# A change to a kernel

A Trainium2 kernel in Tile for eight cores. Each change is traced through the code before it is run; then its result is given, and at the end why.

## The inputs

From the reference program:

~~~python
D_MODEL = 2048
BATCH = 1
SEQ = 256
DEPTH = 2
HEAD_DIM = 128
ATTN_WIDTH = D_MODEL // 2
N_Q_HEADS = ATTN_WIDTH // HEAD_DIM
N_KV_HEADS = max(1, N_Q_HEADS // 4)
GQA_GROUP = N_Q_HEADS // N_KV_HEADS
KV_WIDTH = N_KV_HEADS * HEAD_DIM
WINDOW = 128
BLOCK = 128
GMLP_WIDTH = D_MODEL - ATTN_WIDTH
GMLP_HEAD_DIM = 128
N_GMLP_HEADS = GMLP_WIDTH // GMLP_HEAD_DIM
CHUNK = 128
IN_WIDTH = ATTN_WIDTH + 2 * KV_WIDTH + 2 * GMLP_WIDTH
D_FF = 5632
CONV_WIDTH = 3
ROPE_THETA = 10000.0
EPS = 1e-6
MASK_VALUE = -1e30
kernel_name = "hybrid_window_gqa_sgu_convffn_encoder"
_drawn_inputs = setup_float32
def setup_float32(seed: int = 0) -> dict:
    key = jax.random.key(0)
    ks = jax.random.split(key, 20)
    f32 = jnp.float32
    nrm = lambda k, shape, scale: jax.random.normal(k, shape, f32) * scale
    res_scale = (2.0 * DEPTH) ** -0.5
    return {
        "x": jax.random.normal(ks[0], (BATCH, SEQ, D_MODEL), f32),
        "norm1_g": 1.0 + nrm(ks[1], (DEPTH, D_MODEL), 0.02),
        "w_in": nrm(ks[2], (DEPTH, D_MODEL, IN_WIDTH), D_MODEL ** -0.5),
        "q_norm_g": 1.0 + nrm(ks[3], (DEPTH, HEAD_DIM), 0.02),
        "k_norm_g": 1.0 + nrm(ks[4], (DEPTH, HEAD_DIM), 0.02),
        "sink": nrm(ks[5], (DEPTH, N_Q_HEADS), 0.5),
        "sgu_ln_g": 1.0 + nrm(ks[6], (DEPTH, GMLP_WIDTH), 0.02),
        "sgu_ln_b": nrm(ks[7], (DEPTH, GMLP_WIDTH), 0.02),
        "w_s": nrm(ks[8], (DEPTH, N_GMLP_HEADS, CHUNK, CHUNK), 0.5 * CHUNK ** -0.5),
        "b_s": 1.0 + nrm(ks[9], (DEPTH, N_GMLP_HEADS, CHUNK), 0.02),
        "attn_out_g": 1.0 + nrm(ks[10], (DEPTH, ATTN_WIDTH), 0.02),
        "sgu_out_g": 1.0 + nrm(ks[11], (DEPTH, GMLP_WIDTH), 0.02),
        "w_o": nrm(ks[12], (DEPTH, D_MODEL, D_MODEL), D_MODEL ** -0.5 * res_scale),
        "norm2_g": 1.0 + nrm(ks[13], (DEPTH, D_MODEL), 0.02),
        "w_up": nrm(ks[14], (DEPTH, D_MODEL, 2 * D_FF), D_MODEL ** -0.5),
        "conv_w": nrm(ks[15], (DEPTH, CONV_WIDTH, 2 * D_FF), CONV_WIDTH ** -0.5),
        "conv_b": nrm(ks[16], (DEPTH, 2 * D_FF), 0.01),
        "w_down": nrm(ks[17], (DEPTH, D_FF, D_MODEL), D_FF ** -0.5 * res_scale),
    }
def setup_float32(seed=0):
    import zlib
    import numpy as np
    out = dict(_drawn_inputs(seed))
    spreads = {}
    factors = {'norm1_g': 3.239,
     'q_norm_g': 8.0,
     'k_norm_g': 8.0,
     'sink': 8.0,
     'sgu_ln_g': 8.0,
     'sgu_ln_b': 8.0,
     'b_s': 7.399,
     'attn_out_g': 6.052,
     'sgu_out_g': 6.297,
     'norm2_g': 5.563,
     'conv_b': 8.0}
    for name, (base, spread) in spreads.items():
        noise = np.random.default_rng([zlib.crc32(name.encode()), seed]).standard_normal(out[name].shape)
        drawn = base * np.exp(spread * noise) if base else spread * noise
        out[name] = __import__('jax').numpy.asarray(drawn.astype(out[name].dtype))
    for name, factor in factors.items():
        out[name] = (out[name] * factor).astype(out[name].dtype)
    return out
def setup_inputs():
    return {k: jnp.asarray(v).astype(jnp.bfloat16) for k, v in setup_float32(0).items()}
~~~

## The kernel

This version passes the check below. Parts that the changes do not touch are left out, as marked.

~~~python
import contextlib
import numpy as np
import ml_dtypes
import concourse.bass as bass
import concourse.tile as tile
from concourse import mybir
BF = mybir.dt.bfloat16
HF = mybir.dt.float16
F32 = mybir.dt.float32
AF = mybir.ActivationFunctionType
OP = mybir.AluOpType
AX = mybir.AxisListType
GROUPS = [list(range(8))]
EPS = 1e-6
ALL = ("core_a", "core_b", "hbm")
WINDOW = 3
D, S, DEPTH, HD, FF, FSH = 2048, 256, 2, 128, 5632, 704
# ... lines 18 to 30 left out
def _tables():
# ... lines 32 to 35 left out
    ss = np.concatenate([-s, s], 1)
    tab = np.stack([cc, ss], 1).reshape(2, 128, 2, HD).transpose(1, 2, 0, 3)
# ... lines 38 to 44 left out
class _Plan:
# ... lines 46 to 51 left out
    def op(self, eng, dur, fn, r=(), w=(), banks=(), lat=None, at=0, aset=None, dma=0):
        i = len(self.ops)
        deps = {}
        def add(j, strict=True):
            if j is not None and j != i:
                deps[j] = deps.get(j, False) or strict
        for k in r:
            add(self.writer.get(k))
        for k in w:
            add(self.writer.get(k))
            for j in self.readers.get(k, ()):
                add(j)
        for b in banks:
            for j in b["prev"]:
                add(j)
            if eng == "T" and b["pe"] is not None:
                add(b["pe"], False)
            if eng == "T":
                b["pe"] = i
            b["ops"].append(i)
        for k in r:
            self.readers.setdefault(k, []).append(i)
        for k in w:
            self.writer[k] = i
            self.readers[k] = []
        self.ops.append((eng, dur, fn, deps, self.AFTER[eng] if lat is None else lat, at, aset, dma, self.boost))
        return i
    def bank(self, n):
        b = {"prev": list(self.tenant[n]["ops"]) if n in self.tenant else [], "pe": None, "ops": []}
        if n in self.tenant and not b["prev"]:
            b["prev"] = self.tenant[n]["prev"]
        self.tenant[n] = b
        return b
    def emit(self):
# ... lines 86 to 102 left out
        while len(order) < n:
# ... lines 104 to 114 left out
            eng, dur, fn, deps, lat, _, need, dma, _ = self.ops[i]
# ... lines 116 to 133 left out
def kernel(tc, ins, outs):
    E = mybir.EngineType
    with contextlib.ExitStack() as st:
        st.enter_context(tc.manual_schedule(engines={E.PE, E.Pool, E.SP, E.DVE, E.Activation}))
        _Kernel(tc, ins, outs, st).run()
class _Kernel:
    def __init__(self, tc, ins, outs, st):
        self.tc, self.ins, self.outs, self.nc = tc, ins, outs, tc.nc
        nc = tc.nc
        self.V, self.A, self.T, self.G, self.Q = nc.vector, nc.scalar, nc.tensor, nc.gpsimd, nc.sync
        self.pid = nc.partition_id()
        self.cst = st.enter_context(tc.tile_pool(name="cst", bufs=1))
        self.wp = st.enter_context(tc.tile_pool(name="w", bufs=1))
        self.wk = st.enter_context(tc.tile_pool(name="wk", bufs=1))
        self.ps = st.enter_context(tc.tile_pool(name="ps", bufs=1, space=bass.MemoryType.PSUM))
        self.recent = []
        self.P = _Plan()
# ... lines 151 to 158 stand in the diff
        return self.P.op("A", dur, lambda: self.A.activation(*a, **k), r, w, banks, aset=aset)
    def mm(self, dur, r, w, fn, banks, at=0):
        return self.P.op("T", dur, fn, r, w, banks, at=at)
    def tiny(self, name, n=1):
        return self.cst.tile([128, n], F32, name=name, tag=name)
    def load(self, out, in_):
        return self.Q.dma_start(out=out, in_=in_)
    def dep(self, inst, on):
        self.tc.add_manual_dep(inst.ins, on.ins.name,
                               mybir.DependencyInfo(mybir.DependencyClass.Sync, mybir.DependencyReason.DATA),
                               reason="pace the weight stream")
    def weight(self, out, in_, paced=True):
        d = self.load(out, in_)
# ... lines 172 to 175 left out
    def win_pieces(self, l):
        pid = self.pid
        t = self.wp.tile([128, 16, 448], BF, name="win", tag="win")
        src = self.ins["w_in"][l].rearrange("(k p) c -> p k c", p=128)
# ... lines 180 to 185 left out
    def wo_pieces(self, l):
        t = self.wp.tile([128, 16, 256], BF, name="wo", tag="wo")
        src = self.ins["w_o"][l].rearrange("(k p) c -> p k c", p=128)
        return t, [(t[:, k:k + 4, :], src[:, k:k + 4, :]) for k in (8, 12, 0, 4)]
    def wu_pieces(self, l):
        pid = self.pid
        t = self.wp.tile([128, 16, 1408], BF, name="wu", tag="wu", bufs=2)
        src = self.ins["w_up"][l].rearrange("(k p) c -> p k c", p=128)
# ... lines 194 to 202 left out
    def wd_pieces(self, l):
        t = self.wd_tile()
        src = self.ins["w_down"][l]
        return t, [(t[:n, m, :], src[m * 128:m * 128 + n, :]) for m, n in enumerate((128, 128, 128, 128, 128, 64))]
    def start(self):
        nc, cst, V, T, A, G, P = self.nc, self.cst, self.V, self.T, self.A, self.G, self.P
        ins, pid = self.ins, self.pid
        f_np, b_np = _tables()
        f_d, b_d = nc.inline_tensor(f_np, name="tab_f"), nc.inline_tensor(b_np, name="tab_b")
        xin = self.wd_tile()[:, 0:2, :]
        tf = cst.tile([128, 128], F32, name="tf")
        tab = cst.tile([128, 512], F32, name="tab")
        tb = cst.tile([128, 128], BF, name="tb")
        mask = cst.tile([128, 512], BF, name="mask")
        rowa = cst.tile([18, 128], BF, name="rowa")
        self.load(tb[:], b_d[:, 0:128])
        self.load(rowa[0:16, :], ins["norm1_g"][0:1, :].rearrange("l (a c) -> (l a) c", a=16))
        self.load(rowa[16:18, :], ins["norm1_g"][1:2, bass.ds(pid * 256, 256)].rearrange("l (a c) -> (l a) c", a=2))
        for b in range(2):
            self.load(xin[:, b, :], ins["x"][0, b * 128:b * 128 + 128, :])
# ... lines 223 to 241 stand in the diff
        self.load(rows[6:8, :], ins["sgu_out_g"][:, :])
# ... lines 243 to 248 stand in the diff
        for p in pw[10:]:
            self.weight(*p)
        self.idf, self.idb, self.mask = tf[:], tb[:], mask[:]
        self.tab = tab[:].rearrange("p (t b d) -> p t b d", t=2, b=2)
        self.gqk = gqk
        self.nhalf = cst.tile([128, 1], F32, name="nhalf")
        self.onef = cst.tile([128, 128], F32, name="onef")
        self.oneb = cst.tile([128, 1], BF, name="oneb")
        self.idh = cst.tile([128, 128], HF, name="idh")
        P.op("G", 100, lambda: (G.memset(self.nhalf[:], -0.5), G.memset(self.onef[:], 1.0), G.memset(self.oneb[:], 1.0)),
             w=["ones"])
        P.op("G", 230, lambda: G.tensor_copy(self.idh[:], self.idb), w=["idh"], at=3000)
        self.veca = cst.tile([128, 18], F32, name="veca")
        pv, bk = self.bank(7, [128, 18], BF)
        self.mm(100, [], ["pv"], lambda: T.transpose(pv[:], rowa[:], self.idb[0:18, 0:18]), [bk], at=4000)
        self.v(80, ["pv"], ["veca"], "tensor_copy", self.veca[:], pv[:], banks=[bk])
        n1 = {}
        for b in range(2):
# ... lines 267 to 273 stand in the diff
                    for i in range(4):
                        T.transpose(p[:, i, :], xin[:, b, (4 * q + i) * 128:(4 * q + i) * 128 + 128], self.idb)
                self.mm(400, [], [f"xp{b}{q}"], tr, [bk], at=4500 + 1600 * b)
                dst = self.xga[b][:, 2 * q:2 * q + 2, :].rearrange("p r (j t) -> p (r j) t", j=2)
                if (b, q) != (1, 3):
                    self.v(600, [f"xp{b}{q}", "veca"], [f"xga{b}{q}"], "tensor_tensor", out=dst, in0=p[:],
                           in1=self.veca[:, 4 * q:4 * q + 4].unsqueeze(2).to_broadcast([128, 4, 128]), op=OP.mult, banks=[bk])
                else:
                    def ev(dst=dst, p=p, q=q):
                        for i in range(4):
# ... lines 284 to 290 stand in the diff
        self.v(80, ["pv2"], ["vec"], "tensor_copy", self.vec[:], pv2[:], banks=[bk])
        self.wst = cst.tile([128, 2, 128], BF, name="wst")
        pw_, bk = self.bank(6, [128, 2, 128], BF)
        def trw():
            for l in range(DEPTH):
                T.transpose(pw_[:, l, :], wsn[:, l, :], self.idb)
# ... lines 297 to 311 stand in the diff
        rows = cst.tile([80, 128], BF, name="rowc")
        tail = cst.tile([8, 128], BF, name="rowt")
        cw, cb = ins["conv_w"], ins["conv_b"]
        cwh = cw.rearrange("l t (h f) -> h (l t) f", h=2)
        cbh = cb.rearrange("l (h f) -> h l f", h=2)
        for h in range(2):
            self.load(rows[h * 30:h * 30 + 30, :], cwh[h, :, bass.ds(pid * FSH, 640)].rearrange("x (m c) -> x m c", m=5))
            self.load(rows[60 + h * 10:70 + h * 10, :], cbh[h, :, bass.ds(pid * FSH, 640)].rearrange("l (m c) -> l m c", m=5))
            self.load(tail[0:6, h * 64:h * 64 + 64], cwh[h, :, bass.ds(pid * FSH + 640, 64)])
            self.load(tail[6:8, h * 64:h * 64 + 64], cbh[h, :, bass.ds(pid * FSH + 640, 64)])
        self._rowc, self._rowt = rows, tail
    def ffn_params(self):
        self.vecc = self.cst.tile([128, 88], F32, name="vecc")
        pv, bk = self.bank(0, [128, 88], BF)
        def tr():
            self.T.transpose(pv[:, 0:80], self._rowc[:], self.idb[:80, :80])
            self.T.transpose(pv[:, 80:88], self._rowt[:], self.idb[:8, :8])
        self.mm(200, [], ["pvc"], tr, [bk], at=34000)
# ... lines 330 to 335 stand in the diff
            row = []
            for b in range(2):
# ... lines 338 to 346 stand in the diff
        if t < 3:
            i = 80 + 3 * l + t if m == 10 else (m // 5) * 30 + l * 15 + t * 5 + m % 5
        else:
            i = 86 + l if m == 10 else 60 + (m // 5) * 10 + l * 5 + m % 5
        return self.vecc[:, i:i + 1]
    def rsqrt(self, t, key):
        self.P.op("G", 505, lambda: self.G.tensor_tensor(out=t, in0=t, in1=self.nhalf[:], op=OP.pow), ["ones"], [key])
    def rms_from(self, parts, key, width, name):
        ms, r = self.tiny(name + "m"), self.tiny(name)
        if parts.shape[-1] > 1:
            self.v(80, [key], [name + "m"], "tensor_reduce", out=ms[:], in_=parts, axis=AX.X, op=OP.add)
            parts, key = ms[:], name + "m"
        self.v(70, [key], [name + "m"], "tensor_scalar", out=ms[:], in0=parts, scalar1=1.0 / width, scalar2=EPS, op0=OP.mult, op1=OP.add)
        self.P.op("G", 505, lambda: self.G.tensor_tensor(out=r[:], in0=ms[:], in1=self.nhalf[:], op=OP.pow), [name + "m", "ones"], [name])
# ... lines 361 to 370 left out
    def send(self, us, r, pairs, pattern=None):
        n = self.col["sem"]
        self.col["sem"] += 1
        def go():
            cc = self.cc[1]
            how = {"rearrange": pattern} if pattern else {"repeat": "R p f -> S p R f"}
            inc = sum(cc.remote_dma_broadcast_einops(d, s_, remote_sem=cc.sems[n], **how) for d, s_, _ in pairs)
            cc.wait_inc(cc.sems[n], inc, acquire=[d for d, _, _ in pairs])
        self.P.op("G", 60 * len(pairs), go, [*r, "col"], [k for _, _, k in pairs], lat=740 + us, dma=us)
    def send_x(self, b, srcs, gain, gk, xg, xk):
        xs = self.wk.tile([128, 2, 128], HF, name=f"xs{b}", tag=f"xs{b}")
        (a0, k0, b0), (a1, k1, b1) = srcs
        self.act(200, [k0, gk], [f"xs{b}0"], xs[:, 0, :], a0, AF.Copy, scale=gain(0), banks=[b0])
# ... lines 384 to 395 stand in the diff
        self.lng = [cst.tile([128, 8, 2], F32, name=f"lng{b}") for b in range(2)]
        self.kvg = [cst.tile([128, 8, 64], HF, name=f"kvg{b}") for b in range(2)]
        self.mss = [[cst.tile([128, 8, 1], F32, name=f"mss{i}{b}") for b in range(2)] for i in range(2)]
        ds = [cst.tile([128, 2048], BF, name=f"dsend{b}") for b in range(2)]
        self.dsend = [d[:].rearrange("p (j s c) -> p j s c", j=2, s=8) for d in ds]
        self.xgb = [d[:].bitcast(HF).rearrange("p (r c) -> p r c", r=8) for d in ds]
        dr = [[cst.tile([128, 8, 128], BF, name=f"drecv{b}{j}") for j in range(2)] for b in range(2)]
        self.drecv = dr
        self.mg = [[dr[i][b][:].bitcast(HF) for b in range(2)] for i in range(2)]
        self.xres = [cst.tile([128, 256], F32, name=f"xres{b}") for b in range(2)]
        ap = lambda ts: [t[:] for t in ts]
        kv_outs = ap(self.kvg) + ap(self.lng)
# ... lines 408 to 414 left out
        win, n1 = self.start()
# ... lines 416 to 437 left out
    def seg(self, l, win, b, pt, bk, name, c0, c1, parts, at=0, step=0):
        per = 16 // parts
        for i in range(parts):
            def go(ks=range(i * per, i * per + per)):
                for k in ks:
                    self.T.matmul(pt[:, c0:c1], self.xga[b][:, k // 2, (k % 2) * 128:(k % 2) * 128 + 128], win[:, k, c0:c1],
                                  start=(k == 0), stop=(k == 15))
            qs = sorted({k // 4 for k in range(i * per, i * per + per)})
            self.mm(per * max(40, (c1 - c0) * 0.52), [f"xga{b}{q}" for q in qs], [f"{name}"], go, [bk], at=(at + step * i) if at else 0)
    def mixer_in(self, l, win, n1):
        P, wk = self.P, self.wk
        first = l == 0
        self.kh = wk.tile([128, 256], HF, name="kh", tag="kh")
# ... lines 451 to 457 stand in the diff
                    self.seg(l, win, b, *pts[b], f"pt{b}{n}", c0, c1, parts, at[n], 1500)
        else:
            for b in range(2):
                self.seg(l, win, b, *pts[b], f"pt{b}kv", 0, 64, 1)
                self.seg(l, win, b, *pts[b], f"pt{b}g", 64, 320, 4)
                self.seg(l, win, b, *pts[b], f"pt{b}q", 320, 448, 2)
        self.g, self.qt, self.rq, self.nrq, self.vt = {}, {}, {}, {}, {}
        for b in range(2):
            pt, bk = pts[b]
            r1, r1k = n1[b][1], f"n1{b}"
            gvk, guk = (f"pt{b}gv", f"pt{b}gu") if first else (f"pt{b}g", f"pt{b}g")
            kvs = wk.tile([128, 64], HF, name=f"kvs{b}", tag=f"kvs{b}")
            self.v(135, [f"pt{b}kv", r1k], [f"kvs{b}"], "tensor_scalar", out=kvs[:], in0=pt[:, 0:64], scalar1=r1[:], scalar2=None,
                   op0=OP.mult, banks=[bk])
            self.send(364, [f"kvs{b}"], [(self.kvg[b][:], kvs[:], f"kvg{b}")])
# ... lines 473 to 483 stand in the diff
            t = wk.tile([128, 258], F32, name=f"k{b}", tag=f"hb1{b}")
# ... lines 485 to 505 stand in the diff
            qk = [f"pt{b}q"]
# ... lines 507 to 519 stand in the diff
            self.v(70, [f"rq{b}"], [f"nrq{b}"], "tensor_scalar", out=nrq[:], in0=rq[:], scalar1=-1.0, scalar2=None, op0=OP.mult)
            self.rq[b], self.nrq[b] = rq, nrq
    def split_t(self, n, src, key, hi, lo, hk, lk):
        p, bk = self.bank(n, [128, 128])
        self.mm(230, [key], [hk + "p"], lambda: self.T.transpose(p[:], src, self.idf), [bk])
        self.act(160, [hk + "p"], [hk], hi, p[:], AF.Copy, banks=[bk])
        self.v(200, [hk + "p", hk], [lk], "tensor_tensor", out=lo, in0=p[:], in1=hi, op=OP.subtract, banks=[bk])
    def mixer_out(self, l, wo):
# ... lines 528 to 533 stand in the diff
            def score(b=b, sc=sc, qh=qh, ql=ql):
                T.matmul(sc[:], self.idb, self.mask[:, b * 256:b * 256 + 256], start=True, stop=False)
                T.matmul(sc[:], qh[:], kh[:], start=False, stop=False)
                T.matmul(sc[:], qh[:], kl[:], start=False, stop=False)
                T.matmul(sc[:], ql[:], kh[:], start=False, stop=True)
            self.mm(560, ["kh0", "kh1", "kl0", "kl1", f"qh{b}", f"ql{b}"], [f"sc{b}"], score, [bk])
            mx, nm, es, den = sm(f"mx{b}"), sm(f"nm{b}"), sm(f"es{b}"), sm(f"den{b}")
            self.v(330, [f"sc{b}"], [f"mx{b}"], "tensor_reduce", out=mx[:], in_=sc[:], axis=AX.X, op=OP.max, banks=[bk])
            self.v(70, [f"mx{b}", f"nrq{b}", "nsk"], [f"nm{b}"], "tensor_scalar", out=nm[:], in0=mx[:], scalar1=self.nrq[b][:],
                   scalar2=self.nsk[:, l:l + 1], op0=OP.mult, op1=OP.min)
            pb = wk.tile([128, 256], HF, name=f"pb{b}", tag=f"pb{b}")
            self.act(190, [f"nm{b}", "sk", "gu0", "gu1"], [f"es{b}"], es[:], nm[:], AF.Exp, bias=self.sk[:, l:l + 1], aset="exp")
# ... lines 546 to 550 left out
            self.v(163, [f"den{b}", "idh"], [f"dd{b}"], "tensor_scalar", out=dd[:], in0=self.idh[:], scalar1=den[:], scalar2=None, op0=OP.mult)
# ... lines 552 to 555 left out
            self.mm(200, [f"pb{b}", f"dd{b}"], [f"pp{b}"], tr, [bk])
            pts = [wk.tile([128, 128], HF, name=f"pts{b}{kb}", tag=f"pts{b}{kb}") for kb in range(2)]
            self.v(200, [f"pp{b}"], [f"pts{b}0"], "tensor_copy", pts[0][:], pp[:, 0, :], banks=[bk])
            self.act(160, [f"pp{b}"], [f"pts{b}1"], pts[1][:], pp[:, 1, :], AF.Copy, banks=[bk])
            at, bk = self.bank(6 + b, [128, 128])
            def pv(at=at, pts=pts):
                for kb in range(2):
                    T.matmul(at[:], vt[kb][:], pts[kb][:], start=(kb == 0), stop=(kb == 1))
            self.mm(200, [f"pts{b}0", f"pts{b}1", "vt0", "vt1"], [f"at{b}"], pv, [bk])
            sq = wk.tile([128, 128], BF, name=f"sq{b}", tag=f"sq{b}")
            self.act(160, [f"at{b}"], [f"sq{b}"], sq[:], at[:], AF.Square, banks=[bk])
            ma = wk.tile([128, 128], HF, name=f"ma{b}", tag=f"ma{b}")
# ... lines 568 to 610 stand in the diff
                        T.matmul(po[:, i, :], self.mg[i][b][:, r, :], wo[:, i * 8 + r, :], start=(r == 0), stop=(r == 7))
                self.mm(1200, [f"dr{i}{b}"], [f"po{b}{i}"], half, [bk])
# ... lines 613 to 622 stand in the diff
            self.send_x(b, [(p[:, j, :], f"xt{b}{j}", bk) for j in range(2)], gain, "vec", self.xgb, f"ds{b}")
            self.send_ss(b, self.ssb, f"ssb{b}")
            r2[b] = self.rms_from(self.ssb[b][:].rearrange("p r o -> p (r o)"), f"ssb{b}", D, f"n2{b}")[1]
        return r2
    def up(self, l, wu, r2):
        T, wk = self.T, self.wk
        hs = self.hs = wk.tile([128, 6, 256], BF, name="hs", tag="hs")
        self.order = ORDER = (0, 1, 2, 3, 5, 4)
        def cols(m, h):
            if m == 5:
                return 896
            return (h * 256 + m * 128) if m < 2 else (512 + h * 512 + (m - 2) * 128)
# ... lines 635 to 641 stand in the diff
        self.act(270, ["rbp"], ["rb"], rb[:], pb[:], AF.Copy, banks=[bk])
        for n, m in enumerate(ORDER):
            nt = 2 if m < 5 else 1
            pu, bk = self.bank((4, 5, 6, 7, 2, 3)[n], [128, 2, 256])
            for b in range(2):
                for h in range(nt):
                    for part in range(2):
                        def go(pu=pu, b=b, h=h, m=m, part=part):
                            for k in range(part * 8, part * 8 + 8):
                                T.matmul(pu[:, h, b * 128:b * 128 + 128], wu[:, k, cols(m, h):cols(m, h) + 128],
                                         self.xgb[b][:, k // 2, (k % 2) * 128:(k % 2) * 128 + 128], start=(k == 0), stop=(k == 15))
                        self.mm(530, [f"ds{b}"], [f"pu{m}{h}"], go, [bk])
# ... lines 654 to 669 left out
            sk = f"sl{n % 2}"
# ... lines 671 to 679 left out
    def down_half(self, wd, b, j, n):
        T = self.T
        ms, hs = list(self.order), self.hs
        wj = wd[:].rearrange("p m (s j c) -> p m j s c", s=8, j=2)
        keys = []
        tiles = [self.bank(n + c, [128, 512]) for c in range(2)]
        for group in (ms[:4], ms[4:5], ms[5:]):
            for c in range(2):
                pd, bk = tiles[c]
                def go(group=group, c=c, pd=pd):
# ... lines 690 to 694 left out
        for c in range(2):
            pd, bk = tiles[c]
            dst = self.dsend[b][:, j, 4 * c:4 * c + 4, :].rearrange("p s f -> p (s f)")
            k = f"dsx{b}{j}{c}"
            keys.append(k)
            if c:
                self.act(480, [f"pd{b}{j}{c}"], [k, f"ds{b}"], dst, pd[:], AF.Copy, banks=[bk])
            else:
                self.v(600, [f"pd{b}{j}{c}"], [k, f"ds{b}"], "tensor_copy", dst, pd[:], banks=[bk])
        self.send(728, keys + [f"ds{b}"], [(self.drecv[b][j][:], self.dsend[b][:, j], f"dr{b}{j}")], "R P S F -> S P R F")
    def fold(self, b, j, n, out, key):
        p, bk = self.bank(n, [128, 128])
        def go():
# ... lines 708 to 714 stand in the diff
        gain = lambda j: self.veca[:, 16 + j:17 + j]
        for i, (b, j, n) in enumerate(((0, 0, 4), (0, 1, 6), (1, 0, 2), (1, 1, 4))):
            self.down_half(wd, b, j, n)
        n1 = {}
        for b in range(2):
            srcs = []
            for j in range(2):
                p, bk = self.bank(j, [128, 128])
                def go(p=p, b=b, j=j):
# ... lines 724 to 730 stand in the diff
            self.act(200, [k0, "veca"], [f"xs{b}0"], xs[:, 0, :], a0, AF.Copy, scale=gain(0), banks=[b0])
            self.v(200, [k1, "veca"], [f"xs{b}1"], "tensor_scalar", out=xs[:, 1, :], in0=a1, scalar1=gain(1), scalar2=None, op0=OP.mult,
                   banks=[b1])
# ... lines 734 to 740 stand in the diff
    def send_multi(self, us, r, dst, src, keys):
        self.send(us, r, [(dst, src, keys[0])])
        i = len(self.P.ops) - 1
        deps = self.P.ops[i][3]
        for k in keys[1:]:
            for j in [self.P.writer.get(k), *self.P.readers.get(k, ())]:
                if j is not None and j != i:
                    deps[j] = True
            self.P.writer[k] = i
            self.P.readers[k] = []
    def down_last(self, l, wd):
        og = [t[:].bitcast(BF) for t in self.xga]
# ... lines 753 to 762 left out
~~~

## The check

Each version is built for the chip and then run in the instruction-level simulator with its race detector on. The run must end, and the outputs must be finite and agree with the reference within bounds. A version can fail by a data race, a semaphore race, a deadlock, NaN or inf, wrong values, a read of memory that it has not written, or a refusal by the build. The simulator fills memory that was never written with NaN and refuses most reads of bytes that still belong to an earlier tile. Tile gives a tile its slot at its first write; tiles of one tag take their slots in the order in which the code first writes them, while other ready work may be reordered; a deadlock over slots is found when the kernel is built. The race detector takes semaphore waits and drains, with what follows from them, as order. Queue order serves between TensorE's matmuls and transposes, except in the row-tile case below; on another engine it does not order a compute instruction's write after an earlier compute instruction's read, whatever the distance. It also counts as data races, when nothing orders them, two engines on one PSUM bank and 32-partition quadrant, reads included; two matmuls from different row tiles of one tiling mode into one bank and quadrant; and two Pool instructions in which different Q7 cores both read or both write the same 16 partitions, the cores being counted from each operand's start partition. A wait on an engine's compute instruction covers its earlier compute instructions. Most reads of SBUF or PSUM bytes last written under another tensor's name are refused, padding included.

## Change 1, to the kernel above

~~~diff
--- before.py
+++ after.py
@@ -151,8 +151,8 @@
         self.cc = None
     def bank(self, n, shape, dt=F32):
         return self.ps.tile(shape, dt, name=f"bank{n}", tag=f"bank{n}"), self.P.bank(n)
-    def v(self, dur, r, w, name, *a, banks=(), **k):
-        return self.P.op("V", dur, lambda: getattr(self.V, name)(*a, **k), r, w, banks)
+    def v(self, dur, r, w, name, *a, banks=(), at=0, **k):
+        return self.P.op("V", dur, lambda: getattr(self.V, name)(*a, **k), r, w, banks, at=at)
     def act(self, dur, r, w, *a, banks=(), aset=None, **k):
         if k.get("accum_out") is not None:
             dur += 93
@@ -223,19 +223,15 @@
         win, pw = self.win_pieces(0)
         for p in pw[0:2]:
             self.weight(*p, paced=False)
+        self.load(tab[:], f_d[:, 128:640])
+        gqk = cst.tile([128, 2, 2, 128], BF, name="gqk")
+        for i, n in enumerate(("k_norm_g", "q_norm_g")):
+            self.load(gqk[:, 1 - i], ins[n][:, :].unsqueeze(0).to_broadcast([128, 2, 128]))
+        self.load(tf[:], f_d[:, 0:128])
         for p in pw[2:6]:
             self.weight(*p)
-        gqk = cst.tile([128, 2, 2, 128], BF, name="gqk")
-        for i, n in enumerate(("q_norm_g", "k_norm_g")):
-            self.load(gqk[:, i], ins[n][:, :].unsqueeze(0).to_broadcast([128, 2, 128]))
-        self.load(tab[:], f_d[:, 128:640])
-        self.load(tf[:], f_d[:, 0:128])
         wsn = cst.tile([128, 2, 128], BF, name="wsn")
         self.load(wsn[:], ins["w_s"][:, 0].rearrange("l p q -> p l q"))
-        self.lgb = cst.tile([128, 2, 128], BF, name="lgb")
-        self.load(self.lgb[:], ins["sgu_ln_g"][:, :].unsqueeze(0).to_broadcast([128, 2, 128]))
-        lbb = cst.tile([128, 2, 128], BF, name="lbb")
-        self.load(lbb[:], ins["sgu_ln_b"][:, :].unsqueeze(0).to_broadcast([128, 2, 128]))
         rows = cst.tile([10, 128], BF, name="rows")
         self.load(rows[0:4, :], ins["norm2_g"][:, :].rearrange("l (a c) -> (l a) c", a=2))
         self.load(rows[4:6, :], ins["attn_out_g"][:, :])
@@ -243,6 +239,10 @@
         self.load(rows[8:10, :], ins["b_s"][:, 0, :])
         for p in pw[6:10]:
             self.weight(*p)
+        self.lgb = cst.tile([128, 2, 128], BF, name="lgb")
+        self.load(self.lgb[:], ins["sgu_ln_g"][:, :].unsqueeze(0).to_broadcast([128, 2, 128]))
+        lbb = cst.tile([128, 2, 128], BF, name="lbb")
+        self.load(lbb[:], ins["sgu_ln_b"][:, :].unsqueeze(0).to_broadcast([128, 2, 128]))
         skb = cst.tile([128, 2], BF, name="skb")
         self.load(skb[:], ins["sink"][:, :].rearrange("l o -> o l").to_broadcast([128, 2]))
         self.load(mask[:], b_d[:, 128:640])
@@ -267,7 +267,7 @@
             ss = self.tiny(f"ss0{b}")
             junk = self.wk.tile([128, 2048], BF, name="junk0", tag="hs")
             P.op("A", 1900, lambda b=b, ss=ss, junk=junk: A.activation(junk[:], xin[:, b, :], AF.Square, accum_out=ss[:]),
-                 w=["junk0", f"ss0{b}"], at=5000 + 1600 * b)
+                 w=[f"ss0{b}"], at=5000 + 1600 * b)
             for q in range(4):
                 p, bk = self.bank((b * 4 + q) % 7, [128, 4, 128], BF)
                 def tr(p=p, b=b, q=q):
@@ -284,7 +284,7 @@
                             A.activation(dst[:, i, :], p[:, i, :], AF.Copy, scale=self.veca[:, 4 * q + i:4 * q + i + 1])
                     P.op("A", 1000, ev, [f"xp{b}{q}", "veca"], [f"xga{b}{q}"], [bk])
             n1[b] = self.rms_from(ss[:], f"ss0{b}", D, f"n1{b}")
-            P.op("G", 340, lambda b=b: G.tensor_copy(self.xres[b][:], xin[:, b, bass.ds(pid * 256, 256)]), w=[f"xres{b}"], at=9000)
+            P.op("G", 340, lambda b=b: G.tensor_copy(self.xres[b][:], xin[:, b, bass.ds(pid * 256, 256)]), w=[f"xres{b}0", f"xres{b}128"], at=9000)
         self.vec = cst.tile([128, 10], F32, name="vec")
         pv2, bk = self.bank(7, [128, 10], BF)
         self.mm(100, [], ["pv2"], lambda: T.transpose(pv2[:], rows[:], self.idb[:10, :10]), [bk], at=17500)
@@ -297,15 +297,15 @@
         self.mm(200, [], ["pw"], trw, [bk], at=17500)
         self.v(200, ["pw"], ["wst"], "tensor_copy", self.wst[:], pw_[:], banks=[bk])
         rs = self.tiny("rs", 2)
-        self.v(335, [], ["rs"], "tensor_reduce", out=rs[:], in_=wsn[:], axis=AX.X, op=OP.add)
+        self.v(335, [], ["rs"], "tensor_reduce", out=rs[:], in_=wsn[:], axis=AX.X, op=OP.add, at=17500)
         self.cct = cst.tile([128, 2, 128], F32, name="cct")
         for l in range(DEPTH):
-            self.v(260, ["rs", "vec"], ["cct"], "tensor_scalar", out=self.cct[:, l, :], in0=lbb[:, l, :], scalar1=rs[:, l:l + 1],
-                   scalar2=self.vec[:, 8 + l:9 + l], op0=OP.mult, op1=OP.add)
+            self.v(260, ["rs", "vec"], [f"cct{l}"], "tensor_scalar", out=self.cct[:, l, :], in0=lbb[:, l, :], scalar1=rs[:, l:l + 1],
+                   scalar2=self.vec[:, 8 + l:9 + l], op0=OP.mult, op1=OP.add, at=20000)
         self.sk = self.tiny("sk", 2)
         self.nsk = self.tiny("nsk", 2)
-        self.v(70, [], ["sk"], "tensor_copy", self.sk[:], skb[:])
-        self.v(70, [], ["nsk"], "tensor_scalar", out=self.nsk[:], in0=skb[:], scalar1=-1.0, scalar2=None, op0=OP.mult)
+        self.v(70, [], ["sk"], "tensor_copy", self.sk[:], skb[:], at=20000)
+        self.v(70, [], ["nsk"], "tensor_scalar", out=self.nsk[:], in0=skb[:], scalar1=-1.0, scalar2=None, op0=OP.mult, at=20000)
         return win, n1
     def load_ffn_params(self):
         cst, ins, pid = self.cst, self.ins, self.pid
@@ -330,6 +330,7 @@
         self.v(120, ["pvc"], ["vecc"], "tensor_copy", self.vecc[:], pv[:], banks=[bk])
     def rope_tables(self, l):
         tab = self.tab
+        at = 11500 if l == 0 else 0
         self.tabs = []
         for i in (1, 0):
             g = self.gqk[:, i, l, :]
@@ -338,9 +339,9 @@
                 k = f"rope{i}{b}"
                 tcs = self.cst.tile([128, 128], F32, name=f"tc{i}{b}", tag=f"tc{i}{b}")
                 tsn = self.cst.tile([128, 128], F32, name=f"ts{i}{b}", tag=f"ts{i}{b}")
-                self.v(200, [], [k + "c"], "tensor_tensor", out=tcs[:], in0=tab[:, 0, b, :], in1=g, op=OP.mult)
-                self.v(135, [], [k + "s"], "tensor_tensor", out=tsn[:, 0:64], in0=tab[:, 1, b, 0:64], in1=g[:, 64:128], op=OP.mult)
-                self.v(135, [], [k + "s"], "tensor_tensor", out=tsn[:, 64:128], in0=tab[:, 1, b, 64:128], in1=g[:, 0:64], op=OP.mult)
+                self.v(200, [], [k + "c"], "tensor_tensor", out=tcs[:], in0=tab[:, 0, b, :], in1=g, op=OP.mult, at=at)
+                self.v(135, [], [k + "s0"], "tensor_tensor", out=tsn[:, 0:64], in0=tab[:, 1, b, 0:64], in1=g[:, 64:128], op=OP.mult, at=at)
+                self.v(135, [], [k + "s1"], "tensor_tensor", out=tsn[:, 64:128], in0=tab[:, 1, b, 64:128], in1=g[:, 0:64], op=OP.mult, at=at)
                 row.append((tcs, tsn))
             self.tabs.insert(0, row)
     def cw(self, l, t, m):
@@ -384,12 +385,13 @@
         self.v(200, [k1, gk], [f"xs{b}1"], "tensor_scalar", out=xs[:, 1, :], in0=a1, scalar1=gain(1), scalar2=None, op0=OP.mult, banks=[b1])
         self.send(1456, [f"xs{b}0", f"xs{b}1"], [(xg[b], xs[:].rearrange("p j t -> p (j t)"), xk)])
     def send_ss(self, b, dst, key):
-        junk = self.wk.tile([128, 256], BF, name="junk", tag="junk")
+        junk = self.junk
         ss = self.tiny(f"ss{b}")
-        self.act(310, [f"xres{b}"], [f"ss{b}", "junk"], junk[:], self.xres[b][:], AF.Square, accum_out=ss[:])
+        self.act(310, [f"xres{b}0", f"xres{b}128"], [f"ss{b}"], junk[:], self.xres[b][:], AF.Square, accum_out=ss[:])
         self.send(20, [f"ss{b}"], [(dst[b][:], ss[:], key)])
     def run(self):
         nc, tc, cst, P = self.nc, self.tc, self.cst, self.P
+        self.junk = cst.tile([128, 256], BF, name="junk")
         self.xga = [cst.tile([128, 8, 256], HF, name=f"xga{b}") for b in range(2)]
         self.ssa = [cst.tile([128, 8, 1], F32, name=f"ssa{b}") for b in range(2)]
         self.ssb = [cst.tile([128, 8, 1], F32, name=f"ssb{b}") for b in range(2)]
@@ -451,7 +453,7 @@
         self.kl = wk.tile([128, 256], HF, name="kl", tag="kl")
         pts = [self.bank(4 + b, [128, 448]) for b in range(2)]
         segs = (("kv", 0, 64, 1), ("gv", 64, 192, 2), ("gu", 192, 320, 2), ("q", 320, 448, 2))
-        at = {"kv": 9500, "gv": 11500, "gu": 14500, "q": 18000}
+        at = {"kv": 9000, "gv": 12500, "gu": 16500, "q": 20000}
         if first:
             for n, c0, c1, parts in segs:
                 for b in range(2):
@@ -473,11 +475,11 @@
             g = wk.tile([128, 258], F32, name=f"gate{b}", tag=f"ac0{b}")
             self.g[b] = g
             lns = self.tiny(f"lns{b}", 2)
-            self.act(200, [gvk, r1k], [f"gv{b}", f"lns{b}"], g[:, 0:128], pt[:, 64:192], AF.Gelu_apprx_tanh, scale=r1[:],
+            self.act(200, [gvk, r1k], [f"gv{b}", f"lns{b}a"], g[:, 0:128], pt[:, 64:192], AF.Gelu_apprx_tanh, scale=r1[:],
                      accum_out=lns[:, 0:1], banks=[bk], aset="gelu")
-            junk = wk.tile([128, 128], BF, name="junk2", tag="junk2")
-            self.act(200, [f"gv{b}"], [f"lns{b}", "junk2"], junk[:], g[:, 0:128], AF.Square, accum_out=lns[:, 1:2])
-            self.send(23, [f"lns{b}"], [(self.lng[b][:], lns[:], f"lng{b}")])
+            junk = self.junk
+            self.act(200, [f"gv{b}"], [f"lns{b}"], junk[:, 0:128], g[:, 0:128], AF.Square, accum_out=lns[:, 1:2])
+            self.send(23, [f"lns{b}a", f"lns{b}"], [(self.lng[b][:], lns[:], f"lng{b}")])
             self.act(250, [guk, r1k], [f"gu{b}"], g[:, 128:256], pt[:, 192:320], AF.Gelu_apprx_tanh, scale=r1[:], banks=[bk], aset="gelu")
             kvh = (self.pid // 4) * 2
             half = lambda i, n=1, b=b, kvh=kvh: self.kvg[b][:, bass.ds(kvh + i, n), :].rearrange("p h c -> p (h c)")
@@ -485,21 +487,21 @@
             dst, tmp = t[:, 0:128], t[:, 128:256]
             ssk, rk = self.tiny(f"ssk{b}"), self.tiny(f"rk{b}")
             kk = [f"kvg{b}"]
-            self.act(200, kk, [f"ssk{b}", "junk2"], junk[:], half(0, 2), AF.Square, accum_out=ssk[:])
+            self.act(200, kk, [f"ssk{b}"], junk[:, 0:128], half(0, 2), AF.Square, accum_out=ssk[:])
             tcs, tsn = self.tabs[1][b]
             self.v(200, kk + [f"rope1{b}c"], [f"k{b}d"], "tensor_tensor", out=dst, in0=half(0, 2), in1=tcs[:], op=OP.mult)
             for h in range(2):
                 s = slice(h * 64, h * 64 + 64)
-                self.v(135, kk + [f"rope1{b}s"], [f"k{b}t"], "tensor_tensor", out=tmp[:, s], in0=half(1 - h), in1=tsn[:, s], op=OP.mult)
+                self.v(135, kk + [f"rope1{b}s{h}"], [f"k{b}t{h}"], "tensor_tensor", out=tmp[:, s], in0=half(1 - h), in1=tsn[:, s], op=OP.mult)
             self.v(70, [f"ssk{b}"], [f"rk{b}"], "tensor_scalar", out=rk[:], in0=ssk[:], scalar1=EPS * HD, scalar2=None, op0=OP.add)
             self.rsqrt(rk[:], f"rk{b}")
-            self.v(200, [f"k{b}t"], [f"k{b}d"], "tensor_tensor", out=dst, in0=dst, in1=tmp, op=OP.add)
+            self.v(200, [f"k{b}t0", f"k{b}t1"], [f"k{b}d"], "tensor_tensor", out=dst, in0=dst, in1=tmp, op=OP.add)
             self.vt[b] = wk.tile([128, 128], HF, name=f"vt{b}", tag=f"vt{b}")
             self.act(160, kk, [f"vt{b}"], self.vt[b][:], half(4, 2), AF.Copy)
-            self.v(195, [f"k{b}d", f"rk{b}"], [f"k{b}t"], "tensor_scalar", out=tmp, in0=dst, scalar1=rk[:], scalar2=float(HD) ** 0.5,
+            self.v(195, [f"k{b}d", f"rk{b}"], [f"k{b}t0", f"k{b}t1"], "tensor_scalar", out=tmp, in0=dst, scalar1=rk[:], scalar2=float(HD) ** 0.5,
                    op0=OP.mult, op1=OP.mult)
             s = slice(b * 128, b * 128 + 128)
-            self.split_t(b, tmp, f"k{b}t", self.kh[:, s], self.kl[:, s], f"kh{b}", f"kl{b}")
+            self.split_t(b, tmp, f"k{b}t0", self.kh[:, s], self.kl[:, s], f"kh{b}", f"kl{b}")
             t = wk.tile([128, 258], F32, name=f"q{b}", tag=f"hb0{b}")
             src, dst, tmp = pt[:, 320:448], t[:, 0:128], t[:, 128:256]
             tcs, tsn = self.tabs[0][b]
@@ -507,13 +509,13 @@
             self.v(200, qk + [f"rope0{b}c"], [f"q{b}d"], "tensor_tensor", out=dst, in0=src, in1=tcs[:], op=OP.mult, banks=[bk])
             for h in range(2):
                 s = slice(h * 64, h * 64 + 64)
-                self.v(135, qk + [f"rope0{b}s"], [f"q{b}t"], "tensor_tensor", out=tmp[:, s], in0=src[:, 64 - h * 64:128 - h * 64],
+                self.v(135, qk + [f"rope0{b}s{h}"], [f"q{b}t{h}"], "tensor_tensor", out=tmp[:, s], in0=src[:, 64 - h * 64:128 - h * 64],
                        in1=tsn[:, s], op=OP.mult, banks=[bk])
-            self.v(200, [f"q{b}t"], [f"q{b}d"], "tensor_tensor", out=dst, in0=dst, in1=tmp, op=OP.add)
+            self.v(200, [f"q{b}t0", f"q{b}t1"], [f"q{b}d"], "tensor_tensor", out=dst, in0=dst, in1=tmp, op=OP.add)
             self.qt[b] = [wk.tile([128, 128], HF, name=f"q{n}{b}", tag=f"q{n}{b}") for n in "hl"]
             self.split_t(2 + b, dst, f"q{b}d", self.qt[b][0][:], self.qt[b][1][:], f"qh{b}", f"ql{b}")
             ssq, rq, nrq = self.tiny(f"ssq{b}"), self.tiny(f"rq{b}"), self.tiny(f"nrq{b}")
-            self.act(200, qk, [f"ssq{b}", "junk2"], junk[:], src, AF.Square, accum_out=ssq[:], banks=[bk])
+            self.act(200, qk, [f"ssq{b}"], junk[:, 0:128], src, AF.Square, accum_out=ssq[:], banks=[bk])
             self.v(70, [f"ssq{b}", f"n1{b}m"], [f"rq{b}"], "scalar_tensor_tensor", out=rq[:], in0=n1[b][0][:], scalar=EPS * HD, in1=ssq[:],
                    op0=OP.mult, op1=OP.add)
             self.rsqrt(rq[:], f"rq{b}")
@@ -528,6 +530,34 @@
         T, wk, P = self.T, self.wk, self.P
         sm = self.tiny
         kh, kl, vt, g = self.kh, self.kl, self.vt, self.g
+        for b in range(2):
+            mv, mu2 = sm(f"mv{b}", 2), sm(f"mu{b}")
+            k = f"mu{b}"
+            self.v(85, [f"lng{b}"], [f"mv{b}"], "tensor_reduce", out=mv[:], in_=self.lng[b][:].rearrange("p r j -> p j r"), axis=AX.X, op=OP.add)
+            self.v(70, [], [f"mv{b}"], "tensor_scalar", out=mv[:], in0=mv[:], scalar1=1.0 / 1024, scalar2=None, op0=OP.mult)
+            self.v(70, [f"mv{b}"], [k], "scalar_tensor_tensor", out=mu2[:], in0=mv[:, 0:1], scalar=mv[:, 0:1], in1=mv[:, 1:2],
+                   op0=OP.mult, op1=OP.subtract)
+            self.v(70, [], [k], "tensor_scalar", out=mu2[:], in0=mu2[:], scalar1=-1.0, scalar2=0.0, op0=OP.mult, op1=OP.max)
+            self.v(70, [], [k], "tensor_scalar", out=mu2[:], in0=mu2[:], scalar1=EPS, scalar2=None, op0=OP.add)
+            self.rsqrt(mu2[:], k)
+            z = wk.tile([128, 128], HF, name=f"zn{b}", tag=f"zn{b}")
+            self.v(130, [f"gv{b}", f"mv{b}", k], [f"z{b}"], "tensor_scalar", out=z[:], in0=self.g[b][:, 0:128], scalar1=mv[:, 0:1],
+                   scalar2=mu2[:], op0=OP.subtract, op1=OP.mult)
+            f, bk = self.bank(b, [128, 128])
+            self.mm(80, [f"z{b}", "wst"], [f"f{b}"], lambda f=f, z=z: T.matmul(f[:], self.wst[:, l, :], z[:], start=True, stop=True), [bk])
+            t = wk.tile([128, 258], F32, name=f"sg{b}", tag=f"ac1{b}")
+            self.v(200, [f"f{b}"], [f"sg{b}"], "tensor_tensor", out=t[:, 0:128], in0=f[:], in1=self.lgb[:, l, :], op=OP.mult, banks=[bk])
+            self.v(200, [f"cct{l}"], [f"sg{b}"], "tensor_tensor", out=t[:, 128:256], in0=t[:, 0:128], in1=self.cct[:, l, :], op=OP.add)
+            sg = wk.tile([128, 128], HF, name=f"sgh{b}", tag=f"sgh{b}")
+            self.v(200, [f"sg{b}", f"gu{b}"], [f"sgh{b}"], "tensor_tensor", out=sg[:], in0=t[:, 128:256], in1=self.g[b][:, 128:256], op=OP.mult)
+            sss = sm(f"sss{b}")
+            p, bk = self.bank(b, [128, 128], HF)
+            self.mm(80, [f"sgh{b}", "idh"], [f"sgt{b}"], lambda p=p, sg=sg: T.transpose(p[:], sg[:], self.idh[:]), [bk])
+            ms = wk.tile([128, 128], HF, name=f"ms{b}", tag=f"ms{b}")
+            self.act(250, [f"sgt{b}", "vec"], [f"ms{b}"], ms[:], p[:], AF.Copy, scale=self.vec[:, 6 + l:7 + l], banks=[bk])
+            junk = self.junk
+            self.act(200, [f"sgh{b}"], [f"sss{b}"], junk[:, 0:128], sg[:], AF.Square, accum_out=sss[:])
+            self.send(740, [f"ms{b}", f"sss{b}"], [(self.mg[1][b], ms[:], f"dr1{b}"), (self.mss[1][b][:], sss[:], f"mss1{b}")])
         for b in range(2):
             sc, bk = self.bank(6 + b, [128, 256])
             qh, ql = self.qt[b]
@@ -568,43 +598,15 @@
             self.v(200, [f"at{b}", "vec"], [f"ma{b}"], "tensor_scalar", out=ma[:], in0=at[:], scalar1=self.vec[:, 4 + l:5 + l], scalar2=None,
                    op0=OP.mult, banks=[bk])
             self.send(728, [f"ma{b}"], [(self.mg[0][b], ma[:], f"dr0{b}")])
-            ps, bk = self.bank(b, [128, 1])
+            ps, bk = self.bank(2 + b, [128, 1])
             self.mm(60, [f"sq{b}", "ones"], [f"ps{b}"], lambda ps=ps, sq=sq: T.matmul(ps[:], sq[:], self.oneb[:], start=True, stop=True), [bk])
             sa = sm(f"sa{b}")
             self.v(65, [f"ps{b}"], [f"sa{b}"], "tensor_copy", sa[:], ps[:], banks=[bk])
             self.send(12, [f"sa{b}"], [(self.mss[0][b][:], sa[:], f"mss0{b}")])
-        for b in range(2):
-            mv, mu2 = sm(f"mv{b}", 2), sm(f"mu{b}")
-            k = f"mu{b}"
-            self.v(85, [f"lng{b}"], [f"mv{b}"], "tensor_reduce", out=mv[:], in_=self.lng[b][:].rearrange("p r j -> p j r"), axis=AX.X, op=OP.add)
-            self.v(70, [], [f"mv{b}"], "tensor_scalar", out=mv[:], in0=mv[:], scalar1=1.0 / 1024, scalar2=None, op0=OP.mult)
-            self.v(70, [f"mv{b}"], [k], "scalar_tensor_tensor", out=mu2[:], in0=mv[:, 0:1], scalar=mv[:, 0:1], in1=mv[:, 1:2],
-                   op0=OP.mult, op1=OP.subtract)
-            self.v(70, [], [k], "tensor_scalar", out=mu2[:], in0=mu2[:], scalar1=-1.0, scalar2=0.0, op0=OP.mult, op1=OP.max)
-            self.v(70, [], [k], "tensor_scalar", out=mu2[:], in0=mu2[:], scalar1=EPS, scalar2=None, op0=OP.add)
-            self.rsqrt(mu2[:], k)
-            z = wk.tile([128, 128], HF, name=f"zn{b}", tag=f"zn{b}")
-            self.v(130, [f"gv{b}", f"mv{b}", k], [f"z{b}"], "tensor_scalar", out=z[:], in0=self.g[b][:, 0:128], scalar1=mv[:, 0:1],
-                   scalar2=mu2[:], op0=OP.subtract, op1=OP.mult)
-            f, bk = self.bank(2 * b, [128, 128])
-            self.mm(80, [f"z{b}", "wst"], [f"f{b}"], lambda f=f, z=z: T.matmul(f[:], self.wst[:, l, :], z[:], start=True, stop=True), [bk])
-            t = wk.tile([128, 258], F32, name=f"sg{b}", tag=f"ac1{b}")
-            self.v(200, [f"f{b}"], [f"sg{b}"], "tensor_tensor", out=t[:, 0:128], in0=f[:], in1=self.lgb[:, l, :], op=OP.mult, banks=[bk])
-            self.v(200, ["cct"], [f"sg{b}"], "tensor_tensor", out=t[:, 128:256], in0=t[:, 0:128], in1=self.cct[:, l, :], op=OP.add)
-            sg = wk.tile([128, 128], HF, name=f"sgh{b}", tag=f"sgh{b}")
-            self.v(200, [f"sg{b}", f"gu{b}"], [f"sgh{b}"], "tensor_tensor", out=sg[:], in0=t[:, 128:256], in1=self.g[b][:, 128:256], op=OP.mult)
-            sss = sm(f"sss{b}")
-            p, bk = self.bank(1 + 2 * b, [128, 128], HF)
-            self.mm(80, [f"sgh{b}", "idh"], [f"sgt{b}"], lambda p=p, sg=sg: T.transpose(p[:], sg[:], self.idh[:]), [bk])
-            ms = wk.tile([128, 128], HF, name=f"ms{b}", tag=f"ms{b}")
-            self.act(250, [f"sgt{b}", "vec"], [f"ms{b}"], ms[:], p[:], AF.Copy, scale=self.vec[:, 6 + l:7 + l], banks=[bk])
-            junk = wk.tile([128, 128], BF, name="junk2", tag="junk2")
-            self.act(200, [f"sgh{b}"], [f"sss{b}", "junk2"], junk[:], sg[:], AF.Square, accum_out=sss[:])
-            self.send(740, [f"ms{b}", f"sss{b}"], [(self.mg[1][b], ms[:], f"dr1{b}"), (self.mss[1][b][:], sss[:], f"mss1{b}")])
         r2 = {}
         gain = lambda j: self.vec[:, 2 * l + j:2 * l + j + 1]
         for b in range(2):
-            po, bk = self.bank(2 + b, [128, 2, 256])
+            po, bk = self.bank(b, [128, 2, 256])
             for i in (1, 0):
                 def half(i=i, b=b, po=po):
                     for r in range(8):
@@ -613,10 +615,10 @@
                 _, rr = self.rms_from(self.mss[i][b][:].rearrange("p r o -> p (r o)"), f"mss{i}{b}", 1024, f"rr{i}{b}")
                 for c in ((0, 256),) if i else ((0, 128), (128, 256)):
                     s = slice(*c)
-                    self.v(395 if i else 263, [f"po{b}{i}", f"rr{i}{b}"], [f"xres{b}"] if i else [f"xres{b}", f"xres{b}{c[0]}"],
+                    self.v(395 if i else 263, [f"po{b}{i}", f"rr{i}{b}"], [f"xres{b}0", f"xres{b}128"] if i else [f"xres{b}{c[0]}"],
                            "scalar_tensor_tensor", out=self.xres[b][:, s], in0=po[:, i, s], scalar=rr[:], in1=self.xres[b][:, s],
                            op0=OP.mult, op1=OP.add, banks=[bk])
-            p, bk = self.bank(b, [128, 2, 128])
+            p, bk = self.bank(2 + b, [128, 2, 128])
             for j in range(2):
                 self.mm(230, [f"xres{b}{j * 128}"], [f"xt{b}{j}"], lambda p=p, j=j, b=b: T.transpose(
                     p[:, j, :], self.xres[b][:, j * 128:j * 128 + 128], self.idf), [bk])
@@ -635,7 +637,7 @@
         dg = wk.tile([128, 2, 128], F32, name="dg", tag="dg")
         for b in range(2):
             self.v(195, [f"n2{b}"], [f"dg{b}"], "tensor_scalar", out=dg[:, b, :], in0=self.idf, scalar1=r2[b][:], scalar2=None, op0=OP.mult)
-        pb, bk = self.bank(1, [128, 256])
+        pb, bk = self.bank(0, [128, 256])
         self.mm(560, ["dg0", "dg1", "ones"], ["rbp"], lambda: T.matmul(pb[:], self.onef[:], dg[:].rearrange("p b t -> p (b t)"),
                                                                      start=True, stop=True), [bk])
         rb = wk.tile([128, 256], F32, name="rbc", tag="rbc")
@@ -708,7 +710,7 @@
             for r in range(8):
                 self.T.matmul(p[:], self.idb, self.drecv[b][j][:, r, :], start=(r == 0), stop=(r == 7))
         self.mm(540, [f"dr{b}{j}"], [f"fo{b}{j}"], go, [bk])
-        self.v(200, [f"fo{b}{j}", f"xres{b}"], key, "tensor_tensor", out=out, in0=p[:], in1=self.xres[b][:, j * 128:j * 128 + 128],
+        self.v(200, [f"fo{b}{j}", f"xres{b}{j * 128}"], key, "tensor_tensor", out=out, in0=p[:], in1=self.xres[b][:, j * 128:j * 128 + 128],
                op=OP.add, banks=[bk])
     def down(self, l, wd):
         T = self.T
@@ -724,7 +726,7 @@
                     T.matmul(p[:], self.xres[b][:, j * 128:j * 128 + 128], self.idf, start=True, stop=False)
                     for r in range(8):
                         T.matmul(p[:], self.drecv[b][j][:, r, :], self.idb, start=False, stop=(r == 7))
-                self.mm(800, [f"dr{b}{j}", f"xres{b}"], [f"ft{b}{j}"], go, [bk])
+                self.mm(800, [f"dr{b}{j}", f"xres{b}{j * 128}"], [f"ft{b}{j}"], go, [bk])
                 srcs.append((p[:], f"ft{b}{j}", bk))
             xs = self.wk.tile([128, 2, 128], HF, name=f"xs{b}", tag=f"xs{b}")
             (a0, k0, b0), (a1, k1, b1) = srcs
@@ -734,7 +736,7 @@
             self.send_multi(1456, [f"xs{b}0", f"xs{b}1"], self.xga[b][:], xs[:].rearrange("p j t -> p (j t)"),
                             [f"xga{b}{q}" for q in range(4)])
             for j in range(2):
-                self.fold(b, j, 6 + b, self.xres[b][:, j * 128:j * 128 + 128], [f"xres{b}"])
+                self.fold(b, j, 6 + b, self.xres[b][:, j * 128:j * 128 + 128], [f"xres{b}{j * 128}"])
             self.send_ss(b, self.ssa, f"ssa{b}")
             n1[b] = self.rms_from(self.ssa[b][:].rearrange("p r o -> p (r o)"), f"ssa{b}", D, f"n1{b}")
         return n1
~~~

### Trace

1. Hunks, in order.
   - `v` gains `at`.
   - `start` reorders the `tab`, `gqk`, `tf`, `lgb` and `lbb` loads.
   - The `junk0` key goes (tag "hs").
   - Key `xres{b}` becomes `xres{b}0` and `xres{b}128`.
   - `at` is added to `rs`, `cct`, `sk` and `nsk`, and `cct` becomes `cct{l}`.
   - The rope key `s` becomes `s0`/`s1`.
   - Tiles `junk` and `junk2` become one `self.junk` [128,256] BF.
   - The segment times change.
   - `lns` gains `lns{b}a`, and `k{b}t`, `q{b}t` become `t0`/`t1`.
   - The SGU loop moves ahead of attention, with `f` and `p` on bank b (were 2b and 1+2b).
   - `ps` moves to 2+b, `po` to b, the xres transpose to 2+b, and `pb` to 0.
   - The readers in `fold` and `down` are renamed.

2. `at` is a keyword after `*a`, so it goes to `P.op` and not into the `getattr` call. The local dict `at` and the tile `at` are never passed to `v`.

3. Loads. Does `gqk` keep its layout? `enumerate(("k_norm_g", "q_norm_g"))` with `gqk[:, 1 - i]` puts k at 1 and q at 0, as `gqk[:, i]` did with the names the other way round. `lgb` and `lbb` are still loaded within `start`, before any op that names them. The loads take no plan keys, so only timing moves. The pacing edges in `weight` are partly left out, but the moved loads are plain `load` calls.

4. Scratch. `self.junk` is made at the top of `run`, before `start`. Every writer is an `act` with `accum_out`, and nothing reads it. The slices fit: `half(0, 2)` is 2×64 = 128 columns against `junk[:, 0:128]`, and `send_ss` fills all 256. Write after write on one tile is tracked by Tile from its access history, so dropping the key costs no synchronisation. For `junk0`, either emission order of the two "hs" tiles works, because each is written only once and neither is read. The later `hs` comes after everything.

5. `xres` keys. `start` writes both. For i=1 the op writes both; for i=0, c=(0,128) writes `xres{b}0` and (128,256) writes `xres{b}128`, each with the i=1 op as its earlier writer. The transposes read `xres{b}{j * 128}`, that is 0 and 128. `fold` reads and writes the same half, after the `down` matmul that read it. `send_ss` reads both. No printed line keeps the old name; part of `down_last` is left out.

6. Gate statistics. Does Square still follow Gelu? It reads `gv{b}`, which Gelu writes. The send waits for `lns{b}a` and `lns{b}`. In layer 1 the Gelu's write of `lns{b}a` depends on the layer 0 send, so the old `lns` tile is finished with before the new one takes its slot.

7. k and q halves. The add reads `t0` and `t1`. The scale writes both, and `split_t` reads `t0`, whose writer is the scale. Layer 1's `t1` write no longer depends on the layer 0 transpose by key, but it needs layer 1's `kvg`, which comes far later.

8. Rope halves share one tile `ts{i}{b}` with bufs 1. Could layer 1's `s0` write be emitted before layer 0's h=1 read? Its key deps name only the h=0 reader, and in that order the slot would wait for a release behind it on the same V queue: a deadlock. The two layer 0 reads have the same inputs apart from `s{h}`, long ready, so h=1 is ready when h=0 is. The layer 1 write becomes ready only after h=0 ends plus latency, and it serves a later layer. The picking rule is in left-out lines, so this stays a small risk rather than a finding.

9. Banks. `bank` snapshots the previous tenant's ops, so each tenant must be fully registered before the next is created.
   - Bank 0: k transpose (mm, act, v), then `f0` (mm, v), `sgt0` (mm, act), `po0` (two mm, three v), in layer 0 `pvc` (mm, v), `pb` (mm, act). Each is complete first.
   - Bank 1: k transpose, `f1`, `sgt1`, `po1`.
   - Banks 2 and 3: q transpose, `ps`, the xres transpose with its two `send_x` readers, then `pu` for n=4, 5.
   - `pp`'s bank number is left out, but its printed readers precede `ps`.
   
   Shapes fit: `po` is 2×256×4 = 2048 bytes, one bank. The i=1 group ends before i=0 starts through the `pe` edge, so `start` clearing the bank's bits harms no open sum, as the Trainium skill's PSUM page requires.

10. The moved SGU loop. Its inputs are `lng`, `gv`, `gu`, `wst`, `lgb`, `cct{l}`, `idh`, `vec` and `nhalf` (key `ones`), all written before `mixer_out`. The keys `cct0` and `cct1` match their layers. The send order changes the `cc.sems[n]` numbering identically on all cores, with the same count.

11. The removed bank edge needs care. Before, `f0` took bank 0 after `ps0`, hence after attention, which needs `kvg1` from every core. Now it follows only the k transpose of b=0. In layer 1 the SGU send for b=0 writes dr[1][0] on every peer, and that buffer is read by the peers' `ft` and `fold` for (1,0). Can a peer still be reading? The sender needs `lng0` from that peer, sent after the peer's `pt0g` matmuls. Those use bank 4, after down_half(1,1) and its evacuation, and also need `xga0` from all cores, a send modelled at 740+1456 after `xs0`. The peer's fold(1,0) needs dr10 (one half earlier) and bank 7, last used by half (0,1). Its matmul takes 540, against about 2.8 µs for kv plus g. So it is ready well before `pt0g` can finish, and once ahead of it on TensorE the `lng0` wait covers it. `ft(1,0)` feeds the `xga1` send and is likewise early. For b=1, `lng1` needs `n1` from `ssa1`, which needs every core's fold(1,j). The `lng0` order rests on the emitted queue, not on a key.

12. Weighing. All renamed keys pair up, bank tenants nest, and operands stay legal: GpSimd gains no PSUM operand, and the `accum_out` forms are unchanged. No fault is certain. The riskiest new access is the early layer 1 write into dr[1][0], for which this trace relies on the `lng0` send following `pt0g`, behind fold(1,0). Next comes the rope tile slot. The forecast is a pass, with some chance of a race or slot deadlock from the unseen scheduling rule.

Verdict before the run: it passes the check (chance of passing: 77 in 100).

### Result

The version passed the check.

## Why change 1 passed

A near version deadlocked:

~~~text
concourse.bass_interp.DeadlockException: Deadlock detected!
Tile junk2_334 (needed by I-761, InstActivation from kernel.py::159) is waiting for a slot of tag 'junk2' (without tag= or offset=, a tile's tag is its name) of pool 'wk' (bufs=1); all of that tag's slots are held by junk2_318.
Tile win_255 (needed by I-256, InstDMACopy from kernel.py::165) is waiting for a slot of tag 'win' (without tag= or offset=, a tile's tag is its name) of pool 'w' (bufs=1); all of that tag's slots are held by win_148.
If the tiles on a line above must be live at the same time, raise bufs= for their tag or give some of them another tag.
[cut]
~~~

From that version to this one:

~~~diff
--- before.py
+++ after.py
@@ -386,5 +386,5 @@
         self.send(1456, [f"xs{b}0", f"xs{b}1"], [(xg[b], xs[:].rearrange("p j t -> p (j t)"), xk)])
     def send_ss(self, b, dst, key):
-        junk = self.wk.tile([128, 256], BF, name="junk", tag="junk")
+        junk = self.junk
         ss = self.tiny(f"ss{b}")
         self.act(310, [f"xres{b}0", f"xres{b}128"], [f"ss{b}"], junk[:], self.xres[b][:], AF.Square, accum_out=ss[:])
@@ -392,4 +392,5 @@
     def run(self):
         nc, tc, cst, P = self.nc, self.tc, self.cst, self.P
+        self.junk = cst.tile([128, 256], BF, name="junk")
         self.xga = [cst.tile([128, 8, 256], HF, name=f"xga{b}") for b in range(2)]
         self.ssa = [cst.tile([128, 8, 1], F32, name=f"ssa{b}") for b in range(2)]
@@ -477,6 +478,6 @@
             self.act(200, [gvk, r1k], [f"gv{b}", f"lns{b}a"], g[:, 0:128], pt[:, 64:192], AF.Gelu_apprx_tanh, scale=r1[:],
                      accum_out=lns[:, 0:1], banks=[bk], aset="gelu")
-            junk = wk.tile([128, 128], BF, name="junk2", tag="junk2")
-            self.act(200, [f"gv{b}"], [f"lns{b}"], junk[:], g[:, 0:128], AF.Square, accum_out=lns[:, 1:2])
+            junk = self.junk
+            self.act(200, [f"gv{b}"], [f"lns{b}"], junk[:, 0:128], g[:, 0:128], AF.Square, accum_out=lns[:, 1:2])
             self.send(23, [f"lns{b}a", f"lns{b}"], [(self.lng[b][:], lns[:], f"lng{b}")])
             self.act(250, [guk, r1k], [f"gu{b}"], g[:, 128:256], pt[:, 192:320], AF.Gelu_apprx_tanh, scale=r1[:], banks=[bk], aset="gelu")
@@ -487,5 +488,5 @@
             ssk, rk = self.tiny(f"ssk{b}"), self.tiny(f"rk{b}")
             kk = [f"kvg{b}"]
-            self.act(200, kk, [f"ssk{b}"], junk[:], half(0, 2), AF.Square, accum_out=ssk[:])
+            self.act(200, kk, [f"ssk{b}"], junk[:, 0:128], half(0, 2), AF.Square, accum_out=ssk[:])
             tcs, tsn = self.tabs[1][b]
             self.v(200, kk + [f"rope1{b}c"], [f"k{b}d"], "tensor_tensor", out=dst, in0=half(0, 2), in1=tcs[:], op=OP.mult)
@@ -515,5 +516,5 @@
             self.split_t(2 + b, dst, f"q{b}d", self.qt[b][0][:], self.qt[b][1][:], f"qh{b}", f"ql{b}")
             ssq, rq, nrq = self.tiny(f"ssq{b}"), self.tiny(f"rq{b}"), self.tiny(f"nrq{b}")
-            self.act(200, qk, [f"ssq{b}"], junk[:], src, AF.Square, accum_out=ssq[:], banks=[bk])
+            self.act(200, qk, [f"ssq{b}"], junk[:, 0:128], src, AF.Square, accum_out=ssq[:], banks=[bk])
             self.v(70, [f"ssq{b}", f"n1{b}m"], [f"rq{b}"], "scalar_tensor_tensor", out=rq[:], in0=n1[b][0][:], scalar=EPS * HD, in1=ssq[:],
                    op0=OP.mult, op1=OP.add)
@@ -555,6 +556,6 @@
             ms = wk.tile([128, 128], HF, name=f"ms{b}", tag=f"ms{b}")
             self.act(250, [f"sgt{b}", "vec"], [f"ms{b}"], ms[:], p[:], AF.Copy, scale=self.vec[:, 6 + l:7 + l], banks=[bk])
-            junk = wk.tile([128, 128], BF, name="junk2", tag="junk2")
-            self.act(200, [f"sgh{b}"], [f"sss{b}"], junk[:], sg[:], AF.Square, accum_out=sss[:])
+            junk = self.junk
+            self.act(200, [f"sgh{b}"], [f"sss{b}"], junk[:, 0:128], sg[:], AF.Square, accum_out=sss[:])
             self.send(740, [f"ms{b}", f"sss{b}"], [(self.mg[1][b], ms[:], f"dr1{b}"), (self.mss[1][b][:], sss[:], f"mss1{b}")])
         for b in range(2):
~~~

The place most likely to break was the scratch tile. The change drops the plan keys "junk" and "junk2", so the plan no longer orders the Squares that write it.

In the near version those keys were already gone, but the scratch was still pool tiles: `wk.tile([128, 128], BF, name="junk2", tag="junk2")` in a pool with `bufs=1`. One tile is made per `b` in the mixer and another in the SGU loop. A tile also served later Squares, those for `ssk` and `ssq`. With no key, the plan could emit a later tile's first write before the last write to the tile holding the slot. The message shows the slot wait: `junk2_334`, needed by an activation, waits for the slot held by `junk2_318`. Every write to a `junk2` tile is an `act`, so the held tile's remaining write must be behind that activation on the same in-order engine; the message does not name it. The `win` line is likely a consequence.

Here `self.junk = cst.tile([128, 256], BF, name="junk")` is one tile made once, so no second tile competes for its slot. Nothing reads it, and Tile tracks the overlapping writes. The rule, a tile takes its slot at first write and waits until the holder is released, comes from the language's slot allocation and the message. In the kernel before the change the "junk2" write key kept those writes in code order.

On a chip. No chip run of this version is shown, and a pass in the simulator leaves that open.

The trace in hindsight. Step 4 decided it: one tile made at the top of `run`, nothing reading it. It named write tracking but not the slot deadlock that the shared tile removes; step 8 described that mechanism, for the rope tiles.

Step 2 is false in "the tile `at` are never passed to `v`": the op that writes `ma{b}` passes `in0=at[:]` to `v`. Neither is passed as the keyword `at`, so the step's conclusion stands. Step 4's count, 2×64 = 128, holds.

Step 7 holds in "Layer 1's `t1` write no longer depends on the layer 0 transpose by key": the layer 0 scale is the last writer of `t1`, and the transpose reads only `t0`.

Steps 5, 8, 9 and 11 rested partly on left-out lines or modelled times. The pass settles step 8's slot doubt for this build and step 11's race doubt for this simulated run only.

To carry over. When plan keys that ordered writes to a `bufs=1` scratch tag are removed, check that no later tile of that tag can be first written before the earlier tile's last use on the same engine; a single tile made once has no such slot wait.
